# A change to a kernel

A Trainium2 kernel in raw Bass for eight cores. Each change is traced through the code before it is run; then its result is given, and at the end why.

## The reference

~~~python
import math
import numpy as np
import jax
import jax.numpy as jnp
from jax import lax
D_MODEL = 1024
BATCH = 8
SEQ = 2048
DEPTH = 1
CHUNK = 64
HEAD_DIM = 64
D_FF = 2816
EPS = 1e-6
NEG_INF = -1e30
H_A = 8
KV_A = 2
G_A = H_A // KV_A
WINDOW_A = 128
BACK_A = WINDOW_A // CHUNK
H_B = 8
BACK_B = 8
REL_CLIP = 128
N_REL = 2 * REL_CLIP + 1
QA = H_A * HEAD_DIM
KVA = KV_A * HEAD_DIM
QB = H_B * HEAD_DIM
D_IN = QA + 2 * KVA + 3 * QB
SPLITS = (QA, QA + KVA, QA + 2 * KVA, QA + 2 * KVA + QB, QA + 2 * KVA + 2 * QB)
D_MIX = QA + QB
N_MOD = 9
kernel_name = "hybrid_chunk_causal_swa_sink_relbias_macaron"
def rms_norm(x, g):
    x32 = x.astype(jnp.float32)
    y = x32 * lax.rsqrt(jnp.mean(x32 * x32, axis=-1, keepdims=True) + EPS)
    return y.astype(x.dtype) * g
def swiglu(h, w_gate, w_up, w_down):
    return (jax.nn.silu(h @ w_gate) * (h @ w_up)) @ w_down
def chunk_band(t, n_back):
    b, s, h, d = t.shape
    n = s // CHUNK
    tc = t.reshape(b, n, CHUNK, h, d)
    tp = jnp.pad(tc, ((0, 0), (n_back, 0), (0, 0), (0, 0), (0, 0)))
    return jnp.concatenate([tp[:, j:j + n] for j in range(n_back + 1)], axis=2)
def band_distance(n_back):
    i = jnp.arange(CHUNK, dtype=jnp.int32)[:, None]
    j = jnp.arange((n_back + 1) * CHUNK, dtype=jnp.int32)[None, :]
    return n_back * CHUNK + i - j
def band_valid(n_chunks, n_back):
    kc = (jnp.arange(n_chunks, dtype=jnp.int32)[:, None] - n_back
          + jnp.arange((n_back + 1) * CHUNK, dtype=jnp.int32)[None, :] // CHUNK)
    return kc >= 0
def band_attention(q, k_band, v_band, bias, valid, sink):
    scale = q.shape[-1] ** -0.5
    s = jnp.einsum('bnqhgd,bnshd->bnhgqs', q, k_band).astype(jnp.float32) * scale
    s = jnp.where(valid[None, :, None, None, None, :], s + bias[None, None], NEG_INF)
    if sink is None:
        p = jax.nn.softmax(s, axis=-1)
    else:
        sk = sink.astype(jnp.float32)[None, None, :, :, None, None]
        m = jnp.maximum(jnp.max(s, axis=-1, keepdims=True), sk)
        e = jnp.exp(s - m)
        p = e / (jnp.sum(e, axis=-1, keepdims=True) + jnp.exp(sk - m))
    return jnp.einsum('bnhgqs,bnshd->bnqhgd', p.astype(v_band.dtype), v_band)
def alibi_slopes(n_heads):
    return jnp.asarray(np.array([2.0 ** (-8.0 * (i + 1) / n_heads) for i in range(n_heads)], dtype=np.float32))
def hybrid_mixer(h, w_in, b_in, sinks_a, rel_bias_b, g_grp_a, g_grp_b, w_out, b_out):
    b, s, _ = h.shape
    n = s // CHUNK
    proj = h @ w_in + b_in
    qa, ka, va, qb, kb, vb = jnp.split(proj, SPLITS, axis=-1)
    qa = qa.reshape(b, n, CHUNK, KV_A, G_A, HEAD_DIM)
    ka_band = chunk_band(ka.reshape(b, s, KV_A, HEAD_DIM), BACK_A)
    va_band = chunk_band(va.reshape(b, s, KV_A, HEAD_DIM), BACK_A)
    dist_a = jnp.abs(band_distance(BACK_A)).astype(jnp.float32)
    bias_a = (-alibi_slopes(H_A)[:, None, None] * dist_a[None]).reshape(KV_A, G_A, CHUNK, -1)
    oa = band_attention(qa, ka_band, va_band, bias_a, band_valid(n, BACK_A),
                        sinks_a.reshape(KV_A, G_A)).reshape(b, s, QA)
    qb = qb.reshape(b, n, CHUNK, H_B, 1, HEAD_DIM)
    kb_band = chunk_band(kb.reshape(b, s, H_B, HEAD_DIM), BACK_B)
    vb_band = chunk_band(vb.reshape(b, s, H_B, HEAD_DIM), BACK_B)
    rel_idx = jnp.clip(band_distance(BACK_B), -REL_CLIP, REL_CLIP) + REL_CLIP
    bias_b = rel_bias_b.astype(jnp.float32)[:, rel_idx][:, None]
    ob = band_attention(qb, kb_band, vb_band, bias_b, band_valid(n, BACK_B), None).reshape(b, s, QB)
    y = jnp.concatenate([rms_norm(oa, g_grp_a), rms_norm(ob, g_grp_b)], axis=-1)
    return y @ w_out + b_out
def sandwich(x, y_fn, g_pre, g_post, shift, scale, gate, weight):
    h = rms_norm(x, g_pre) * (1.0 + scale[:, None, :]) + shift[:, None, :]
    y = rms_norm(y_fn(h), g_post)
    return x + weight * gate[:, None, :] * y
def setup_inputs(seed: int = 0) -> dict:
    key = jax.random.key(seed)
    ks = jax.random.split(key, 32)
    f32 = jnp.float32
    def w(k, shape, fan_in, mult=1.0):
        return jax.random.normal(k, shape, f32) * (mult * fan_in ** -0.5)
    def gain(k, n):
        return 1.0 + 0.05 * jax.random.normal(k, (DEPTH, n), f32)
    def bias(k, n):
        return 0.02 * jax.random.normal(k, (DEPTH, n), f32)
    return {
        "x": jax.random.normal(ks[0], (BATCH, SEQ, D_MODEL), f32),
        "c": jax.random.normal(ks[1], (BATCH, D_MODEL), f32),
        "w_ada": w(ks[2], (DEPTH, D_MODEL, N_MOD * D_MODEL), D_MODEL, 0.3),
        "b_ada": bias(ks[3], N_MOD * D_MODEL),
        "g_pre_ffn1": gain(ks[4], D_MODEL),
        "w_gate1": w(ks[5], (DEPTH, D_MODEL, D_FF), D_MODEL),
        "w_up1": w(ks[6], (DEPTH, D_MODEL, D_FF), D_MODEL),
        "w_down1": w(ks[7], (DEPTH, D_FF, D_MODEL), D_FF),
        "g_post_ffn1": gain(ks[8], D_MODEL),
        "g_pre_mix": gain(ks[9], D_MODEL),
        "w_in": w(ks[10], (DEPTH, D_MODEL, D_IN), D_MODEL),
        "b_in": bias(ks[11], D_IN),
        "sinks_a": jax.random.normal(ks[12], (DEPTH, H_A), f32),
        "rel_bias_b": 0.5 * jax.random.normal(ks[13], (DEPTH, H_B, N_REL), f32),
        "g_grp_a": gain(ks[14], QA),
        "g_grp_b": gain(ks[15], QB),
        "w_out": w(ks[16], (DEPTH, D_MIX, D_MODEL), D_MIX),
        "b_out": bias(ks[17], D_MODEL),
        "g_post_mix": gain(ks[18], D_MODEL),
        "g_pre_ffn2": gain(ks[19], D_MODEL),
        "w_gate2": w(ks[20], (DEPTH, D_MODEL, D_FF), D_MODEL),
        "w_up2": w(ks[21], (DEPTH, D_MODEL, D_FF), D_MODEL),
        "w_down2": w(ks[22], (DEPTH, D_FF, D_MODEL), D_FF),
        "g_post_ffn2": gain(ks[23], D_MODEL),
    }
def reference(x, c, w_ada, b_ada, g_pre_ffn1, w_gate1, w_up1, w_down1, g_post_ffn1,
              g_pre_mix, w_in, b_in, sinks_a, rel_bias_b, g_grp_a, g_grp_b, w_out, b_out,
              g_post_mix, g_pre_ffn2, w_gate2, w_up2, w_down2, g_post_ffn2):
    bsz = c.shape[0]
    for l in range(DEPTH):
        mod = (jax.nn.silu(c) @ w_ada[l] + b_ada[l]).reshape(bsz, N_MOD, D_MODEL)
        x = sandwich(x, lambda h: swiglu(h, w_gate1[l], w_up1[l], w_down1[l]),
                     g_pre_ffn1[l], g_post_ffn1[l], mod[:, 0], mod[:, 1], mod[:, 2], 0.5)
        x = sandwich(x, lambda h: hybrid_mixer(h, w_in[l], b_in[l], sinks_a[l], rel_bias_b[l],
                                               g_grp_a[l], g_grp_b[l], w_out[l], b_out[l]),
                     g_pre_mix[l], g_post_mix[l], mod[:, 3], mod[:, 4], mod[:, 5], 1.0)
        x = sandwich(x, lambda h: swiglu(h, w_gate2[l], w_up2[l], w_down2[l]),
                     g_pre_ffn2[l], g_post_ffn2[l], mod[:, 6], mod[:, 7], mod[:, 8], 0.5)
    return x
~~~

## The kernel

This version passes the check below. Parts that the changes do not touch are left out, as marked.

~~~python
import numpy as np
from contextlib import ExitStack
import concourse.bass as bass
import concourse.mybir as mybir
from concourse.bass_utils import run_bass_kernel_spmd
F32 = mybir.dt.float32
BF16 = mybir.dt.bfloat16
AF = mybir.ActivationFunctionType
ALU = mybir.AluOpType
D = 1024
SEQ = 2048
DFF = 2816
NJ = DFF // 128
TPH = 8
NSLOT = 3
NFIRST = 7
EPS = 1e-6
NEGM = -30000.0
ENGS = ('pe', 'act', 'dve', 'pool', 'sp')
EST = {'pe': 0.2, 'act': 0.62, 'dve': 0.68, 'pool': 0.6, 'sp': 0.1}
LAT = 0.2
class Sched:
    def __init__(self):
        self.ops = {e: [] for e in ENGS}
        self.cnt = {}
        self.last_w = {}
        self.readers = {}
        self.known = {e: {} for e in ENGS}
        self.reg_prev = {}
        self.reg_cur = {}
        self.restart()
    def restart(self):
        self.t = {e: 0.0 for e in ENGS}
        self.tdma = 0.0
        self.tw = {}
        self.tr = {}
    def avail(self, eng, reads, writes):
        t = 0.0
        for k in list(reads) + list(writes):
            e, f = self.tw.get(k, (eng, 0.0))
            t = max(t, f + (0.0 if e == eng else LAT))
        for k in writes:
            for e, f in self.tr.get(k, {}).items():
                t = max(t, f + (0.0 if e == eng else LAT))
        return t
    def model(self, eng, reads, writes, dma, cost):
        t0 = max(self.t[eng], self.avail(eng, reads, writes))
        if dma is None:
# ... lines 49 to 64 left out
    def phase(self, region):
        prev = self.reg_prev.setdefault(region, {})
        cur = self.reg_cur.setdefault(region, {})
        if cur:
            self.reg_prev[region] = dict(cur)
            self.reg_cur[region] = {}
    def _need(self, eng, ev, needs):
        key, val = ev
        if self.known[eng].get(key, 0) >= val:
            return
        if needs.get(key, 0) < val:
            needs[key] = val
    def op(self, eng, fn, reads=(), writes=(), dma=None, regions=(), cost=None):
        self.model(eng, reads, writes, dma, cost)
        needs = {}
        own = ('E', eng)
        for r in reads:
            ev = self.last_w.get(r)
            if ev is not None:
                if eng == 'pe' and ev[0] == own:
                    continue
                self._need(eng, ev, needs)
        strict = eng != 'pe'
        for w in writes:
            ev = self.last_w.get(w)
            if ev is not None and (strict or ev[0] != own):
                self._need(eng, ev, needs)
            for ev in self.readers.get(w, ()):
                if strict or ev[0] != own:
                    self._need(eng, ev, needs)
        for rg in regions:
            for k, v in self.reg_prev.get(rg, {}).items():
                if k != own:
                    self._need(eng, (k, v), needs)
        for k, v in needs.items():
            self.known[eng][k] = v
        if dma is None:
            key, inc = own, 1
        else:
            key, inc = ('D', dma), 16
        val = self.cnt.get(key, 0) + inc
        self.cnt[key] = val
        ev = (key, val)
        for w in writes:
            self.last_w[w] = ev
            self.readers[w] = []
        for r in reads:
            lst = self.readers.setdefault(r, [])
            lst[:] = [e for e in lst if e[0] != key]
            lst.append(ev)
        for rg in regions:
            cur = self.reg_cur.setdefault(rg, {})
            cur[key] = max(cur.get(key, 0), val)
        self.ops[eng].append((sorted(needs.items(), key=str), fn, key, inc))
        return ev
def _win_perm():
    QA0, KA0, VA0, QB0, KB0, VB0 = 0, 512, 640, 768, 1280, 1792
    idx = []
    for g in range(4):
        for kv in range(2):
            h = kv * 4 + g
            idx += list(range(QA0 + h * 64, QA0 + (h + 1) * 64))
    idx += list(range(QB0, QB0 + 512)) + list(range(KB0, KB0 + 512)) + list(range(VB0, VB0 + 512))
    idx += list(range(KA0, KA0 + 128)) + list(range(VA0, VA0 + 128))
    return np.array(idx, dtype=np.int64)
HORDER = [0, 1, 2, 3, 4, 5, 6, 7]
# ... lines 131 to 151 left out
def build_nc(stage=3, dbg=False):
    nc = bass.Bass("TRN2", target_bir_lowering=False)
    def din(name, shape, dt=F32):
        return nc.dram_tensor(name, list(shape), dt, kind="ExternalInput")
# ... lines 156 to 174 left out
    out_d = nc.dram_tensor("out", [SEQ, D], F32, kind="ExternalOutput").ap()
    ggd = nc.dram_tensor("gg_rows", [3, 8, 128], F32, kind="Internal").ap()
    es = ExitStack()
    def sb(name, shape, dt):
        return es.enter_context(nc.sbuf_tensor(name, list(shape), dt))
    X = sb("X", [128, TPH, D], F32)
    HT = sb("HT", [128, 8, 1024], BF16)
    R1 = sb("R1", [128, 11264], F32)
    R2 = sb("R2", [128, 11264], F32)
    RING = sb("RING", [128, NSLOT, 8, 512], BF16)
    KAP = sb("KAP", [128, 512], BF16)
    KBP = sb("KBP", [128, 4, 512], BF16)
    VAP = sb("VAP", [128, 4, 130], BF16)
    VBP = sb("VBP", [128, 4, 520], BF16)
    GG = sb("GG", [128, 1024], F32)
    EA = sb("EA", [128, 2, 8, 128], BF16)
    EB = sb("EB", [128, 4, 8, 128], BF16)
    QPX = sb("QPX", [128, 1024], BF16)
    XH = sb("XH", [128, 2, 1024], F32)
    SG = sb("SG", [128, 2, 512], F32)
    COLA = sb("COLA", [128, 80], F32)
    COLB = sb("COLB", [128, 69], F32)
    MODT = COLA[:, 0:72]
    GMOD = sb("GMOD", [128, 3, 8], F32)
    IDENT = sb("IDENT", [128, 128], F32)
    IDENTB = sb("IDENTB", [128, 128], BF16)
    YB = sb("YB", [128, 1024], BF16)
    GC = sb("GC", [128, 8], F32)
    SC = sb("SC", [128, 8], BF16)
    NHALF = sb("NHALF", [128, 2], F32)
    EXPS = sb("EXPS", [128, 8], F32)
    EPSC = sb("EPSC", [128, 1], F32)
    SINK = sb("SINK", [128, 8], F32)
    ST = sb("ST", [128, 128], F32)
    BHL = sb("BHL", [128, 1664], BF16)
    ONES = sb("ONES", [128, 128], BF16)
    PSALL = es.enter_context(nc.psum_tensor("psall", [128, 8, 512], F32))
    PS = [PSALL[:, i, :] for i in range(8)]
    PSB = PSALL[:].bitcast(BF16)
    GT = YB[0:8, 0:256].bitcast(F32)
    JNK = SG[:].bitcast(BF16)[:, 0, :]
    VECA = R2[0:80, 2048:2176]
    VECB = R2[0:69, 2304:2432]
    BROW0 = R2[0:1, 0:1664]
    XHB = XH[:].bitcast(BF16)
    R1b = R1[:].bitcast(BF16)
    R2b = R2[:].bitcast(BF16)
    RINGF = RING[:].bitcast(F32).rearrange("p s k c -> p s (k c)")
    SG1B = SG[:].bitcast(BF16)[:, 1, :]
    WOUT = R1b[:, 14336:22528].rearrange("p (i k c) -> p i k c", i=2, c=512)
    ADAB = [(R1b[:, 3072:7168], range(6, 14), 0), (R1b[:, 11264:15360], range(0, 8), 1),
            (R1b[:, 7168:11264], range(14, 22), 0), (R1b[:, 18432:22528], range(14, 22), 1)]
    ADAB = [(a.rearrange("p (k c) -> p k c", c=512), [("AT", j, tb) for j in js]) for a, js, tb in ADAB]
    AT = R1b.rearrange("p (b j t) -> p b j t", b=2, t=512)
    R1R = ("R1lo", "R1hi")
    WD = R2b.rearrange("p (j t) -> p j t", t=1024)
    QAT = R2b[:, 0:4096].rearrange("p (g t) -> p g t", t=1024)
    QBT = R2b[:, 4096:8192].rearrange("p (g t) -> p g t", t=1024)
    KBT = R2b[:, 8192:12288].rearrange("p (g t) -> p g t", t=1024)
    KAT = R2b[:, 12288:13312]
    VA = R2b[:, 13312:14352].rearrange("p (t e) -> p t e", e=130)
    VB = R2b[:, 14352:18512].rearrange("p (t e) -> p t e", e=520)
    NPT = 6
    PT = [R1b[:, 11264 + i * 512:11264 + (i + 1) * 512] for i in range(NPT)]
    QAP = [R2b[:, 18512 + i * 1024:18512 + (i + 1) * 1024].rearrange("p (a g q) -> p a g q", a=2, g=4) for i in range(2)]
    QBP = [v.rearrange("p (h q) -> p h q", q=128) for v in (R2b[:, 20560:21584], QPX[:])]
    S = Sched()
    stcol = [0]
    def newst(n=1):
        c = stcol[0]
        if c + n > 128:
            c = 0
        stcol[0] = c + n
        return c
    ring_items = []
    ring_state = {'issued': 0, 'cycle': 0}
    ring_slot = []
    ring_free = [True] * 8 + [False] * 2
    def ring_pump():
        while ring_state['issued'] < len(ring_items):
            i = ring_state['issued']
            slot = ring_slot[i]
            if not ring_free[slot]:
                return
            ring_free[slot] = False
            dst, src = ring_items[i](slot)
            S.op('pool', (lambda e, dst=dst, src=src: e.dma_start(out=dst, in_=src)),
                 writes=[("ring", slot)] + slot_keys(slot), dma=("ring", slot),
                 regions=("R2",) if NSLOT <= slot < 8 else ())
            ring_state['issued'] = i + 1
            for fn in ring_after.pop(i, ()):
                fn()
    ring_after = {}
    def slot_keys(slot):
        if slot < 8:
            return []
        return ADAB[slot - 6][1]
    def ring_keys(i):
        assert ring_state['issued'] > i, (i, ring_state)
        return [("ring", ring_slot[i])] + slot_keys(ring_slot[i])
    def ring_release(i):
        ring_free[ring_slot[i]] = True
        ring_pump()
    def rbuf(slot):
        if slot < NSLOT:
            return RING[:, slot, :, :]
        if slot >= 8:
            return ADAB[slot - 6][0]
        return R2b[:, (slot - NSLOT) * 4096:(slot - NSLOT + 1) * 4096].rearrange("p (k c) -> p k c", c=512)
    def full(src):
        return lambda slot: (rbuf(slot), src)
    def part256(src):
        return lambda slot: (RING[:, slot, :, 0:256], src)
    def xpair(src):
        return lambda slot: (RINGF[:, slot, :].rearrange("p (a d) -> p a d", a=2), src)
    def plan_half(hf):
        plan = {}
        def add(tag, item, slot=None):
            plan[tag] = len(ring_items)
            ring_items.append(item)
            if slot is None:
                slot = ring_state['cycle']
                ring_state['cycle'] = (slot + 1) % NSLOT
            ring_slot.append(slot)
        def ada(i, hh, slot=None):
            add(("ada", i, hh), full(wada_d[2 * i + hh]), slot)
        for g in range(11):
            if hf == 0 and g in (8, 9):
                for n in ((0, 1, 2, 3) if g == 8 else (4, 5)):
                    ada(2 + n // 2, n % 2, 8 + n % 2)
            add(("gu", 0, g), full(wgu_d[0][g]), g if hf == 0 and 3 <= g < 8 else None)
        if hf == 0:
            for n in range(8):
                ada(5 + n // 2, n % 2)
        for tag, i in ((("win", 4, 0), 4), (("win", 3, 0), 3), (("win", 0), 0), (("win", 1), 1), (("win", 2), 2),
                       (("win", 4, 1), 4), (("win", 3, 1), 3)):
            add(tag, part256(win4_d) if i == 4 else full(win_d[i]))
        for g in range(11):
            add(("gu", 1, g), full(wgu_d[1][g]))
        for g in range(NFIRST):
            add(("gu", 1, g + 11), full(wgu_d[1][g]))
        if hf == 0:
# ... lines 317 to 321 left out
    def ps_key(i):
        return ("ps", i)
    def dma_sp(out, in_, writes, reads=(), ch=None, regions=()):
        S.op('sp', lambda e: e.dma_start(out=out, in_=in_), reads=reads, writes=writes,
             dma=ch, regions=regions)
    def x_load(t, r0, reads=()):
        dma_sp(X[:, t, :], x_d[r0:r0 + 128, :], [("X", t)], reads=reads, ch=("x", t))
    def x_first(ts):
        for t in ts:
            S.op('pool', (lambda e, t=t: e.dma_start(out=X[:, t, :], in_=x_d[t * 128:(t + 1) * 128, :])),
                 writes=[("X", t)], dma=("xf", t))
    def setup_weights():
        x_first(range(4))
        for n, (i, hh) in enumerate(((1, 0), (1, 1), (0, 0), (0, 1))):
            S.op('pool', (lambda e, n=n, i=i, hh=hh: e.dma_start(out=ADAB[n][0], in_=wada_d[2 * i + hh])),
                 writes=[("adab", n)] + ADAB[n][1],
                 dma=("adab", n))
    def setup():
        dma_sp(IDENT[:], ident_d, [("ident",)], ch=("c", 0))
# ... lines 341 to 372 left out
    MASK = QPX[:, 0:512]
    def load_tables():
        for i, (dst, src, key) in enumerate(((MASK, maskB_d, ("qbp", 1)),
                                             (EB[:].rearrange("p a h q -> p (a h q)"), rbT_d, ("eb",)),
                                             (EA[:].rearrange("p a h q -> p (a h q)"), biasA_d, ("ea",)))):
            S.op('pool', (lambda e, dst=dst, src=src: e.dma_start(out=dst, in_=src)), writes=[key], dma=("tab", i))
    def table_op(ty):
        S.op('dve', lambda e: e.scalar_tensor_tensor(
            out=EB[:, ty, :, :], in0=EB[:, ty, :, :], scalar=8.0,
            in1=MASK[:, ty * 128:(ty + 1) * 128].unsqueeze(1).broadcast_to([128, 8, 128]),
            op0=ALU.mult, op1=ALU.add), reads=[("qbp", 1), ("eb",)], writes=[("eb",)])
    def ada_mm(lhs, keys, i, hh):
        bank = 7
        def fn(e):
            ins = None
            for cc in range(4):
                for k in range(8):
                    ins = e.matmul(PS[bank][:, cc:cc + 1], lhsT=lhs[:, k, cc * 128:(cc + 1) * 128],
                                   rhs=SC[:, k:k + 1], start=(k == 0), stop=(k == 7))
            return ins
# ... lines 393 to 397 left out
    def ada_item(i, hh):
        idx = plans[0][("ada", i, hh)]
        ada_mm(rbuf(ring_slot[idx]), ring_keys(idx), i, hh)
        ring_release(idx)
    def make_gmod(s):
        S.op('dve', lambda e: e.scalar_tensor_tensor(out=GMOD[:, s, :], in0=MODT[:, (3 * s + 1) * 8:(3 * s + 1) * 8 + 8],
                                                     scalar=1.0, in1=COLB[:, 8 * s:8 * s + 8],
                                                     op0=ALU.add, op1=ALU.mult),
             reads=[("modt", 3 * s + 1, 0), ("modt", 3 * s + 1, 1), ("colb",)], writes=[("gmod", s)])
    def make_gg(s, wgt):
        gi = 3 * s + 2
        S.op('dve', lambda e: e.scalar_tensor_tensor(out=GC[:], in0=MODT[:, gi * 8:gi * 8 + 8], scalar=wgt,
                                                     in1=COLB[:, 24 + 8 * s:32 + 8 * s], op0=ALU.mult, op1=ALU.mult),
             reads=[("modt", gi, 0), ("modt", gi, 1), ("colb",)], writes=[("gc",)])
        S.op('pe', lambda e: e.transpose(out=PS[7][0:8, 0:128], in_=GC[:], identity=IDENT[:]),
             reads=[("gc",), ("ident",)], writes=[ps_key(7)])
        S.op('dve', lambda e: e.tensor_copy(out=GT, in_=PS[7][0:8, 0:128]), reads=[ps_key(7)], writes=[("yb", 0)])
        dma_sp(ggd[s], GT, [("ggd", s)], reads=[("yb", 0)], ch=("ggd", s))
    def load_gg(s):
        dma_sp(GG[:], ggd[s].rearrange("a b -> (a b)").partition_broadcast(128), [("gg",)],
               reads=[("ggd", s)], ch=("gg",))
    XBUF = [(XHB[:, 0, 0:1024], [("xh", 0)]), (XHB[:, 1, 0:1024], [("xh", 1)]),
            (YB[:], [("yb", 0), ("yb", 1)]), (SG1B, [("sg", 1)])]
    def rstd_act(c, c3):
        c2 = newst(1)
        S.op('act', lambda e: e.activation(out=ST[:, c2:c2 + 1], in_=ST[:, c:c + 1], func=AF.Sqrt, bias=EPSC[:, 0:1], scale=1.0),
             reads=[("st", c), ("epsc",)], writes=[("st", c2)])
        S.op('dve', lambda e: e.reciprocal(out=ST[:, c3:c3 + 1], in_=ST[:, c2:c2 + 1]),
             reads=[("st", c2)], writes=[("st", c3)])
    def rstd(c, c3, n=1):
        k0 = [("st", c + i) for i in range(n)]
        k1 = [("st", c3 + i) for i in range(n)]
        S.op('pool', lambda e: e.tensor_scalar(out=ST[:, c3:c3 + n], in0=ST[:, c:c + n], scalar1=EPS, scalar2=None, op0=ALU.add),
             reads=k0, writes=k1, cost=0.35)
        S.op('pool', lambda e: e.tensor_tensor(out=ST[:, c3:c3 + n], in0=ST[:, c3:c3 + n], in1=NHALF[:, 0:n], op=ALU.pow),
             reads=k1 + [("nhalf",)], writes=k1)
    def front(src, keys, xb, root=None):
        front_scale(src, keys, xb, front_square(src, keys, root or rstd))
    def front_square(src, keys, root=rstd):
        c = newst(1)
        c3 = newst(1)
        S.op('act', lambda e: e.activation(out=JNK[:], in_=src, func=AF.Square, scale=1.0 / 32, accum_out=ST[:, c:c + 1]),
             reads=keys, writes=[("sg", 0), ("st", c)], cost=1.25)
        root(c, c3)
        return c3
    def front_scale(src, keys, xb, c3):
        dst, dkeys = XBUF[xb]
        S.op('dve', lambda e: e.tensor_scalar(out=dst, in0=src, scalar1=ST[:, c3:c3 + 1], scalar2=None, op0=ALU.mult),
             reads=keys + [("st", c3)], writes=dkeys, cost=0.7)
    def mod_evac(s, k, dst, psrc, pkey, wkeys, on_act):
        rd = [pkey, ("gmod", s), ("modt", 3 * s, 0), ("modt", 3 * s, 1)]
        sh = MODT[:, 3 * s * 8 + k:3 * s * 8 + k + 1]
        if on_act:
            S.op('act', lambda e: e.activation(out=dst, in_=psrc, func=AF.Identity, bias=sh, scale=GMOD[:, s, k:k + 1]),
                 reads=rd, writes=wkeys, cost=0.38)
        else:
            S.op('dve', lambda e: e.tensor_scalar(out=dst, in0=psrc, scalar1=GMOD[:, s, k:k + 1], scalar2=sh,
                                                  op0=ALU.mult, op1=ALU.add),
                 reads=rd, writes=wkeys, cost=0.28)
    def back(s, t, xb, bank, split=True):
        src, skeys = XBUF[xb]
        where = lambda k: (bank + 1, (k - 4) * 128) if split and k >= 4 else (bank, k * 128)
        def fn(e):
            ins = None
            for k in range(8):
                bk, c0 = where(k)
                ins = e.transpose(out=PSB[:, bk, c0:c0 + 128], in_=src[:, k * 128:(k + 1) * 128],
                                  identity=IDENTB[:])
            return ins
        S.op('pe', fn, reads=skeys + [("identb",)], writes=[ps_key(bank)] + ([ps_key(bank + 1)] if split else []), cost=0.65)
        for k in range(8):
            bk, c0 = where(k)
            mod_evac(s, k, HT[:, k, t * 128:(t + 1) * 128], PSB[:, bk, c0:c0 + 128], ps_key(bk),
                     [("HT", t, k)], bk != bank)
    def start_block(s):
        for t in range(4):
            src, skeys = XBUF[t]
            front(X[:, t, :], [("X", t)], t, rstd_act)
            def fn(e, t=t, src=src):
                ins = None
                for k in range(8):
                    ins = e.transpose(out=PSB[:, k // 2, (k % 2) * 512 + t * 128:(k % 2) * 512 + (t + 1) * 128],
                                      in_=src[:, k * 128:(k + 1) * 128], identity=IDENTB[:])
                return ins
            S.op('pe', fn, reads=skeys + [("identb",)], writes=[ps_key(b) for b in range(4)])
    def start_block_evac(s):
        for k in range(8):
            mod_evac(s, k, HT[:, k, 0:512], PSB[:, k // 2, (k % 2) * 512:(k % 2) * 512 + 512], ps_key(k // 2),
                     [("HT", t, k) for t in range(4)], (k // 2) % 2 == 1)
    def postnorm_residual(t, b0, b1, final, hf):
        assert b1 == b0 + 1
        c, c3 = post_square(b0, b1)
        post_gate(t, b0, b1, c)
        post_add(t, final, hf, c3)
    def post_square(b0, b1):
        c = newst(1)
        c3 = newst(1)
        S.op('act', lambda e: e.activation(out=JNK.rearrange("p (a b) -> p a b", a=2), in_=PSALL[:, b0:b0 + 2, :],
                                           func=AF.Square, scale=1.0 / 32, accum_out=ST[:, c:c + 1]),
             reads=[ps_key(b0), ps_key(b1)], writes=[("sg", 0), ("st", c)], cost=1.25)
        rstd(c, c3)
        return c, c3
    def post_gate(t, b0, b1, c):
        xb = t % 2
        S.op('dve', lambda e: e.tensor_tensor(
            out=XH[:, xb, :].rearrange("p (a b) -> p a b", a=2), in0=PSALL[:, b0:b0 + 2, :],
            in1=GG[:].rearrange("p (a b) -> p a b", a=2), op=ALU.mult),
            reads=[ps_key(b0), ps_key(b1), ("gg",), ("st", c)], writes=[("xh", xb)], cost=1.25)
    def post_add(t, final, hf, c3):
        xb = t % 2
        S.op('dve', lambda e: e.scalar_tensor_tensor(
            out=X[:, t, :], in0=XH[:, xb, :], scalar=ST[:, c3:c3 + 1], in1=X[:, t, :], op0=ALU.mult, op1=ALU.add),
            reads=[("X", t), ("xh", xb), ("st", c3)], writes=[("X", t)], cost=1.25)
        if final:
            r0 = (hf * TPH + t) * 128
            dma_sp(out_d[r0:r0 + 128, :], X[:, t, :], writes=[], reads=[("X", t)], ch=("o", t))
            if hf == 0:
                x_load(t, (TPH + t) * 128)
    def gu_order(n):
        o = [(g, jj, 0) for g in range(n) for jj in range(2)] + [(g, jj, 1) for g in range(n) for jj in range(2)]
        return o + [(g, jj, tb) for g in range(n, 11) for jj in range(2) for tb in range(2)]
    def wd_piece(f, g):
        S.op('pool', lambda e: e.dma_start(out=WD[:, 2 * g:2 * g + 2, :], in_=wd_d[f][g]),
             writes=[("wd", g)] + ([("ring", NSLOT + g // 2)] if g < 10 else []), dma=("wd", g), regions=("R2",))
    def gu_phase(hf, f, order, hooks, after_g, wd_at):
        plan = plans[hf]
        if f == 0:
            for r in R1R:
                S.phase(r)
            if hf == 1:
                S.phase("R2")
        for q in wd_at.get(-1, ()):
            wd_piece(f, q)
        last = {}
        for i, (g, jj, tb) in enumerate(order):
            last[g] = i
        for i, (g, jj, tb) in enumerate(order):
            for h in hooks.get(i, ()):
                h()
            idx = plan[("gu", f, g)]
            g = g % 11
            rb = rbuf(ring_slot[idx])
            j = g * 2 + jj
            bG = (i % 3) * 2
            bU = bG + 1
            sgi = i % 2
            def fn(e, rb=rb, jj=jj, tb=tb, bG=bG, bU=bU):
                ins = None
                for k in range(8):
                    e.matmul(PS[bG][:], lhsT=rb[:, k, jj * 128:(jj + 1) * 128],
                             rhs=HT[:, k, tb * 512:(tb + 1) * 512], start=(k == 0), stop=(k == 7))
                for k in range(8):
                    ins = e.matmul(PS[bU][:], lhsT=rb[:, k, 256 + jj * 128:256 + (jj + 1) * 128],
                                   rhs=HT[:, k, tb * 512:(tb + 1) * 512], start=(k == 0), stop=(k == 7))
                return ins
            S.op('pe', fn, reads=ring_keys(idx) + [("HT", tb * 4 + tt, k) for tt in range(4) for k in range(8)],
                 writes=[ps_key(bG), ps_key(bU)], regions=("R2",) if NSLOT <= ring_slot[idx] < 8 else ())
            S.op('act', (lambda e, bG=bG, sgi=sgi: e.activation(out=SG[:, sgi, :], in_=PS[bG][:], func=AF.Silu)),
                 reads=[ps_key(bG)], writes=[("sg", sgi)])
            S.op('dve', (lambda e, bU=bU, sgi=sgi, j=j, tb=tb: e.tensor_tensor(
                out=AT[:, tb, j, :], in0=SG[:, sgi, :], in1=PS[bU][:], op=ALU.mult)),
                reads=[("sg", sgi), ps_key(bU)], writes=[("AT", j, tb)], regions=(R1R[tb],))
            g = order[i][0]
            if last[g] == i:
                ring_release(idx)
                for q in wd_at.get(g, ()):
                    wd_piece(f, q)
                for h in after_g.get(g, ()):
                    h()
    def down_phase(hf, final, before_post, after_post):
        for t in range(TPH):
            banks = (0, 1) if t % 2 == 0 else (2, 3)
            for hh in range(2):
                bk = banks[hh]
                if t == 0 and hh == 0:
                    for g in range(11):
                        def fn(e, t=t, hh=hh, bk=bk, g=g):
                            ins = None
                            for j in (2 * g, 2 * g + 1):
                                ins = e.matmul(PS[bk][:], lhsT=AT[:, t // 4, j, (t % 4) * 128:(t % 4 + 1) * 128],
                                               rhs=WD[:, j, hh * 512:(hh + 1) * 512], start=(j == 0), stop=(j == NJ - 1))
                            return ins
                        S.op('pe', fn, reads=[("AT", 2 * g, 0), ("AT", 2 * g + 1, 0), ("wd", g)],
                             writes=[ps_key(bk)], regions=R1R + ("R2",))
                    continue
                def fn(e, t=t, hh=hh, bk=bk):
                    ins = None
                    for j in range(NJ):
                        ins = e.matmul(PS[bk][:], lhsT=AT[:, t // 4, j, (t % 4) * 128:(t % 4 + 1) * 128],
                                       rhs=WD[:, j, hh * 512:(hh + 1) * 512], start=(j == 0), stop=(j == NJ - 1))
                    return ins
                S.op('pe', fn, reads=[("AT", j, t // 4) for j in range(NJ)] + [("wd", g) for g in range(11)],
                     writes=[ps_key(bk)], regions=R1R + ("R2",))
            before_post(t)
            postnorm_residual(t, banks[0], banks[1], final, hf)
            after_post(t)
    def mixer(hf):
# ... lines 595 to 599 left out
        def evac_T(dst, bank, bcol, wkey):
            i = ev_i[0]
            ev_i[0] += 1
            if i % 2 == 0:
                S.op('act', lambda e: e.activation(out=dst, in_=PS[bank][:], func=AF.Identity,
                                                   bias=COLB[:, bcol:bcol + 1], scale=1.0),
                     reads=[ps_key(bank), ("colb",)], writes=[wkey], regions=("R2",))
            else:
                S.op('dve', lambda e: e.tensor_scalar(out=dst, in0=PS[bank][:], scalar1=COLB[:, bcol:bcol + 1],
                                                      scalar2=None, op0=ALU.add),
                     reads=[ps_key(bank), ("colb",)], writes=[wkey], regions=("R2",))
        def proj_T(tag, g, dst3, gi, bcol, name, tb, bank):
            idx = plan[tag]
            slot = ring_slot[idx]
            def fn(e):
                ins = None
                for k in range(8):
                    ins = e.matmul(PS[bank][:], lhsT=RING[:, slot, k, g * 128:(g + 1) * 128],
                                   rhs=HT[:, k, tb * 512:(tb + 1) * 512], start=(k == 0), stop=(k == 7))
                return ins
            S.op('pe', fn, reads=ring_keys(idx) + [("HT", tb * 4 + tt, k) for tt in range(4) for k in range(8)],
                 writes=[ps_key(bank)], cost=1.73)
            dst = dst3[:, gi, tb * 512:(tb + 1) * 512] if gi is not None else dst3[:, tb * 512:(tb + 1) * 512]
            evac_T(dst, bank, bcol, (name, gi, tb))
        def proj_V(tag, t, bank):
            idx = plan[tag]
            slot = ring_slot[idx]
            def fn(e):
                for k in range(8):
                    e.matmul(PS[bank][:], lhsT=HT[:, k, t * 128:(t + 1) * 128], rhs=RING[:, slot, k, 0:512],
                             start=(k == 0), stop=False)
                return e.matmul(PS[bank][:], lhsT=ONES[:, :], rhs=BHL[:, 0:512], start=False, stop=True)
            S.op('pe', fn, reads=ring_keys(idx) + [("HT", t, k) for k in range(8)] + [("ones",), ("bhi",), ("blo",)],
                 writes=[ps_key(bank)], cost=1.95)
            S.op('act', lambda e: e.copy(out=VB[:, t, :].rearrange("p (h e) -> p h e", e=65)[:, :, 0:64],
                                         in_=PS[bank][:].rearrange("p (h d) -> p h d", d=64)),
                 reads=[ps_key(bank)], writes=[("VB", t)], regions=("R2",))
        def proj_VA(tag, t, bank):
            idx = plan[tag]
            slot = ring_slot[idx]
            def fn(e):
                for k in range(8):
                    e.matmul(PS[bank][:, 0:128], lhsT=HT[:, k, t * 128:(t + 1) * 128],
                             rhs=RING[:, slot, k, 128:256], start=(k == 0), stop=False)
                return e.matmul(PS[bank][:, 0:128], lhsT=ONES[:, :], rhs=BHL[:, 512:640], start=False, stop=True)
# ... lines 645 to 683 left out
            def fn(e):
                ins = None
                for k in range(8):
                    ins = e.matmul(PS[bank][:], lhsT=RING[:, slot, k, part * 256 + jj * 128:part * 256 + (jj + 1) * 128],
                                   rhs=HT[:, k, 0:512], start=(k == 0), stop=(k == 7))
                return ins
# ... lines 690 to 703 left out
        def ht_keys(ts):
            return [("HT", t, k) for t in ts for k in range(8)]
# ... lines 706 to 726 left out
        for m in range(TPH):
            M = hf * TPH + m
# ... lines 729 to 733 left out
        NU = len(units)
        SBANKS = (0, 1, 5)
        tyB = {0: 0, -1: 1, -2: 2, -3: 2, -4: 3}
        def kv_src(m, koff):
            mk = m + koff
            if mk >= 0:
                ka = KAT[:, mk * 128:(mk + 1) * 128]
                kb = lambda j: KBT[:, j, mk * 128:(mk + 1) * 128]
                kk = [("KAT", None, mk // 4)], [("KBT", j, mk // 4) for j in range(4)], [("VA", mk), ("vaones",)], [("VB", mk), ("vbones",)]
                return ka, kb, VA[:, mk, :], VB[:, mk, :], kk
            pk = 4 + mk
            ka = KAP[:, pk * 128:(pk + 1) * 128]
            kb = lambda j: KBP[:, j, pk * 128:(pk + 1) * 128]
            return ka, kb, VAP[:, pk, :], VBP[:, pk, :], [[("kvp", i)] for i in range(4)]
        def pads(m):
            qb_ = m % 2
            tl = slice(m * 128, (m + 1) * 128)
            qbv = QBP[qb_].rearrange("p (j r) q -> p j r q", r=2)
            for r in range(2):
                rows = slice(r * 64, r * 64 + 64)
                S.op('dve', (lambda e, r=r, rows=rows: e.tensor_copy(out=QAP[qb_][rows, r, :, :], in_=QAT[rows, :, tl])),
                     reads=[("QAT", g, m // 4) for g in range(4)], writes=[("qap", qb_)], regions=("R2",), cost=0.27)
                S.op('dve', (lambda e, r=r, rows=rows: e.tensor_copy(out=qbv[rows, :, r, :], in_=QBT[rows, :, tl])),
                     reads=[("QBT", g, m // 4) for g in range(4)], writes=[("qbp", qb_)], regions=("R2",), cost=0.27)
        def s_deps(u):
            m, kind, a, ko, x, n = units[u]
            kk = kv_src(m, ko)[4]
            return kk[0 if kind == "A" else 1] + [("qap" if kind == "A" else "qbp", m % 2)], [ps_key(SBANKS[u % 3])]
        def pv_deps(u):
            m, kind, a, ko, x, n = units[u]
            kk = kv_src(m, ko)[4]
            h0 = (8 if kind == "B" else 0) + 4 * a
            return kk[2 if kind == "A" else 3] + [("pt", u % NPT)], [ps_key(2 + i // 7) for i in (h0, h0 + 3)]
# ... lines 767 to 773 left out
                def fn(e):
                    e.matmul(PS[sb_][:], lhsT=IDENTB[:], rhs=EA[:, ko + 1, a * 4:(a + 1) * 4, :].rearrange("p h q -> p (h q)"),
                             start=True, stop=False)
                    return e.matmul(PS[sb_][:], lhsT=ka, rhs=QAP[qb_][:, a, :, :].rearrange("p g q -> p (g q)"),
                                    start=False, stop=True)
                rd = kk[0] + [("qap", qb_), ("ea",), ("identb",)]
            else:
                def fn(e):
                    ins = e.matmul(PS[sb_][:], lhsT=IDENTB[:],
                                   rhs=EB[:, tyB[ko], a * 4:(a + 1) * 4, :].rearrange("p h q -> p (h q)"),
                                   start=True, stop=False)
                    for jj in range(2):
                        j = a * 2 + jj
                        ins = e.matmul(PS[sb_][:, jj * 256:(jj + 1) * 256], lhsT=kb(j),
                                       rhs=QBP[qb_][:, 2 * j:2 * j + 2, :].rearrange("p h q -> p (h q)"),
                                       start=False, stop=(jj == 1))
                    return ins
# ... lines 791 to 797 left out
        def oslot(i, m):
            bank = 2 + i // 7
            first = (m, bank) not in started
            started.add((m, bank))
            return bank, (i % 7) * 65, first
# ... lines 803 to 807 left out
            def fn(e):
                ins = None
                for i in range(4):
                    bk, c, st_ = slots[i]
                    rhs = va[:, a * 65:(a + 1) * 65] if kind == "A" else vb[:, (4 * a + i) * 65:(4 * a + i + 1) * 65]
                    ins = e.matmul(PS[bk][:, c:c + 65], lhsT=PT[pi][:, i * 128:(i + 1) * 128], rhs=rhs, start=st_,
                                   stop=False, skip_group_check=True)
                return ins
# ... lines 816 to 840 left out
        def o_norm(m, v):
            yb = m % 2
            c3 = newst(2)
            for grp in range(2):
                S.op('act', (lambda e, grp=grp: e.activation(out=JNK[:, 0:512], in_=XH[:, yb, grp * 512:(grp + 1) * 512],
                                                             func=AF.Square, scale=512.0 ** -0.5,
                                                             accum_out=ST[:, c3 + grp:c3 + grp + 1])),
                     reads=[("xh", yb)], writes=[("sg", 0), ("st", c3 + grp)], cost=0.85)
            c5 = newst(2)
            rstd(c3, c5, 2)
            v["o"] = c5
        def o_scale(m, v):
            yb = m % 2
            c5 = v["o"]
            for grp in range(2):
                S.op('dve', (lambda e, grp=grp: e.tensor_scalar(out=YB[:, grp * 512:(grp + 1) * 512],
                                                                in0=XH[:, yb, grp * 512:(grp + 1) * 512],
                                                                scalar1=ST[:, c5 + grp:c5 + grp + 1], scalar2=None,
                                                                op0=ALU.mult)),
                     reads=[("xh", yb), ("st", c5 + grp)], writes=[("yb", grp)], cost=0.5)
        def tail_a(m, bank):
            def fn(e):
                ins = None
                for k in range(8):
                    ins = e.transpose(out=PSB[:, bank, k * 128:(k + 1) * 128],
                                      in_=YB[:, k * 128:(k + 1) * 128], identity=IDENTB[:])
                return ins
# ... lines 868 to 873 left out
        def tail_b(m):
            hold[0] = True
            for hh in range(2):
                def fn2(e, hh=hh):
                    for k in range(8):
                        e.matmul(PS[6 + hh][:], lhsT=HT[:, k, m * 128:(m + 1) * 128], rhs=WOUT[:, hh, k, :],
                                 start=(k == 0), stop=False)
                    return e.matmul(PS[6 + hh][:], lhsT=ONES[:, :], rhs=BHL[:, 640 + hh * 512:640 + (hh + 1) * 512],
                                    start=False, stop=True)
                S.op('pe', fn2, reads=[("wo", hh)] + [("HT", m, k) for k in range(8)] + [("ones",), ("bhi",), ("blo",)],
                     writes=[ps_key(6 + hh)], regions=("R1hi",), cost=1.95)
        def back2(m):
            back(2, m, m % 2, 6)
        chains = {}
        hold = [False]
# ... lines 889 to 891 left out
        def first_free(banks):
            return min(banks, key=lambda b: S.avail('pe', [], [ps_key(b)]))
# ... lines 894 to 899 left out
            def sq():
                v["q"], v["p"] = post_square(6, 7)
            def gate():
                post_gate(m, 6, 7, v["q"])
                hold[0] = False
            def fsq():
                v["f"] = front_square(X[:, m, :], fx)
# ... lines 907 to 917 left out
        def can_run(m):
            steps = chains[m]
            if steps[0][0] == 'pe' and hold[0]:
                return False
            return m - 1 not in chains or len(chains[m - 1]) <= len(steps) - 2
        def run_step(m):
            chains[m].pop(0)[2]()
            if not chains[m]:
                del chains[m]
                ready.add(m)
        def step_time(m):
            eng, deps, fn = chains[m][0]
            return S.avail(eng, *deps())
        def run_due():
            for m in sorted(chains):
                while m in chains and can_run(m) and chains[m][0][0] != 'pe':
                    if step_time(m) > max(S.t[chains[m][0][0]], S.t['pe']) + 0.05:
                        break
                    run_step(m)
        def source(u):
            for lst, ok in ((early, True), (mid, True), (gus, 3 in ready)):
                if not ok:
                    return None
                while lst and lst[0][0] is None:
                    lst.pop(0)[2]()
                if lst:
                    return lst
            return None
        def chunk(lst):
            idx, keys, fn = lst.pop(0)
            if lst is gus:
                gpos[1] += 1
            fn(first_free(cbanks))
            while lst and lst[0][0] is None:
                lst.pop(0)[2]()
            if late[0]:
                wdq[0] += 1
                if wdq[0] % 2 == 0 and wdq[0] <= 16:
                    wd_piece(1, wdq[0] // 2 - 1)
        def finish_until(mm):
            while any(m <= mm for m in chains):
                run_step([m for m in sorted(chains) if can_run(m)][0])
        pend = []
        first = {}
        for x, un in enumerate(units):
            first.setdefault(un[0], x)
        pads(0)
        pads4 = False
        ngu = 4 * NFIRST
        gpos = [None, 0]
        saved = False
        u = 0
        while u < NU or pend or chains:
            run_due()
            m = units[u][0] if u < NU else TPH
            if hf == 0 and not saved and not early and not mid:
                saved = True
                save_kv()
            if not pads4 and not early and u >= first[3]:
                pads4 = True
                pads(4)
            if u >= NU and not pend and not late[0]:
                late[0] = True
                S.phase("R2")
                cbanks[:] = [0, 1, 5, 2, 3, 4]
            cand = []
            for c in sorted(chains):
                if can_run(c) and chains[c][0][0] == 'pe':
                    cand.append((step_time(c), 0, lambda c=c: run_step(c)))
            if pend:
                def pv():
                    w = pend.pop(0)
                    if pv_unit(w):
                        mm = units[w][0]
                        finish_until(mm - 2)
                        finalize(mm)
                        chain(mm)
# ... lines 995 to 997 left out
                def su():
                    s_unit(u)
                    pend.append(u)
# ... lines 1001 to 1004 left out
            if lst and (late[0] or not hold[0]) and ring_state['issued'] > lst[0][0]:
                t = S.avail('pe', ring_keys(lst[0][0]) + lst[0][1], [ps_key(first_free(cbanks))])
                prio = 3
                if lst is gus and u < NU:
                    if gpos[1] < ngu * (u - gpos[0]) / (NU - gpos[0]):
                        prio = 1.5
                    elif gpos[1] >= ngu:
                        t += 0.8
                cand.append((t, prio, lambda: chunk(lst)))
# ... lines 1014 to 1029 left out
        load_gg(2)
        o = [(g, jj, 1) for g in range(NFIRST, NFIRST + 3) for jj in range(2)]
        o += [(10, jj, tb) for jj in range(2) for tb in range(2)]
        return o + [(g + 11, jj, 1) for g in range(NFIRST) for jj in range(2)]
    def save_kv():
        for i, (dst, src, keys) in enumerate((
                (KAP[:], KAT[:, 512:1024], [("KAT", None, 1)]),
                (KBP[:], KBT[:, :, 512:1024], [("KBT", j, 1) for j in range(4)]),
                (VAP[:], VA[:, 4:8, :], [("VA", t) for t in range(4, 8)] + [("vaones",)]),
                (VBP[:], VB[:, 4:8, :], [("VB", t) for t in range(4, 8)] + [("vbones",)]))):
            dma_sp(dst, src, [("kvp", i)], reads=keys, ch=("kv", i), regions=("R2",))
    wd_late = {7: [8], 8: [9], 9: [10]}
    def first_tiles():
        for t in range(4, 7):
            front(X[:, t, :], [("X", t)], t - 4, rstd_act)
    def hooks_first():
        def h1():
            back(0, 4, 0, 6)
            front(X[:, 7, :], [("X", 7)], 0, rstd_act)
        def gates():
            make_gg(0, 0.5)
            load_gg(0)
        a = {1: [h1], 2: [lambda: back(0, 5, 1, 6)], 3: [lambda: back(0, 6, 2, 6)], 4: [lambda: back(0, 7, 0, 6)]}
        for n, i in enumerate((12, 13, 17, 18, 22, 23)):
            a[i] = [lambda n=n: ada_item(2 + n // 2, n % 2)]
        a[11] = [lambda: wd_piece(0, 10)]
        a[14] = [gates]
        a[24] = [lambda: make_gmod(1)]
        return a
    def down_mix(hf):
        def before(t):
            if hf != 0:
                return
            ada_item(5 + t // 2, t % 2)
            if t == 1:
                make_gg(1, 1.0)
            if t == 5:
                make_gmod(2)
            if t == 7:
                make_gg(2, 0.5)
            if 3 <= t < 7:
                table_op(t - 3)
        def after(t):
            if t < TPH - 1:
                front(X[:, t, :], [("X", t)], t % 2)
            if t >= 1:
                back(1, t - 1, (t - 1) % 2, 4)
        down_phase(hf, False, before, after)
    def down_final(hf):
        def after(t):
            if hf != 0:
                return
            idx = plans[0][("xp", t // 2)]
            src = RINGF[:, ring_slot[idx], (t % 2) * 1024:(t % 2) * 1024 + 1024]
            front(src, ring_keys(idx), 2 + t % 2)
            if t % 2 == 1:
                ring_release(idx)
            if t >= 1:
                back(0, t - 1, 2 + (t - 1) % 2, 4)
        down_phase(hf, True, lambda t: None, after)
    wd_plain = {-1: [0]}
    for q in range(10):
        wd_plain[q] = [q + 1]
    setup_weights()
    setup()
    S.phase("R2")
    ring_after[plans[0][("gu", 0, 1)]] = [lambda: x_first(range(4, TPH))]
    ring_pump()
    start_block(0)
    for n, (i, hh) in enumerate(((1, 0), (1, 1), (0, 0), (0, 1))):
        ada_mm(ADAB[n][0], [("adab", n)] + ADAB[n][1], i, hh)
        if n == 1:
            make_gmod(0)
    ring_free[8] = ring_free[9] = True
    ring_pump()
    start_block_evac(0)
    first_tiles()
    for hf in range(2):
        if hf == 0:
            gu_phase(0, 0, gu_order(7), hooks_first(), {10: [load_tables]},
                     {5: [0], 6: [1, 2, 3], 7: [4, 5, 6, 7], 8: [8, 9]})
        else:
            gu_phase(1, 0, gu_order(2), {1: [lambda: back(0, 7, 3, 6)]}, {}, wd_plain)
        down_mix(hf)
        rest = mixer(hf)
        gu_phase(hf, 1, rest, {}, {}, wd_late)
        down_final(hf)
        if hf == 0:
            load_gg(0)
    sem_keys = sorted(S.cnt.keys(), key=str)
    sems = {}
    for i, k in enumerate(sem_keys):
        sems[k] = es.enter_context(nc.semaphore(f"s{i}"))
    def run_engine(e, name):
        for needs, fn, key, inc in S.ops[name]:
            for k, v in needs:
                e.wait_ge(sems[k], v)
            ins = fn(e)
            ins.then_inc(sems[key], inc)
        if name == 'sp':
            for k in sem_keys:
                e.wait_ge(sems[k], S.cnt[k])
    with nc.Block() as block:
        @block.tensor
        def _(e):
            run_engine(e, 'pe')
        @block.scalar
        def _(e):
            run_engine(e, 'act')
        @block.vector
        def _(e):
            run_engine(e, 'dve')
        @block.gpsimd
        def _(e):
            run_engine(e, 'pool')
        @block.sync
        def _(e):
            run_engine(e, 'sp')
    es.close()
    return nc
_NC_CACHE = {}
# ... lines 1151 to 1161 left out
        idx = np.clip(q_ - s_ - koff * 128, -128, 128) + 128
        for slot, h in enumerate(HORDER):
# ... lines 1164 to 1169 left out
    def cols(w, n):
        return np.ascontiguousarray(w.reshape(8, 128, w.shape[1] // n, n).transpose(2, 1, 0, 3))
    def gu(a, b):
        return np.ascontiguousarray(np.concatenate([cols(f(inp[a])[0], 256), cols(f(inp[b])[0], 256)], axis=3))
    def down(a):
        return np.ascontiguousarray(f(inp[a])[0].reshape(11, 2, 128, 1024).transpose(0, 2, 1, 3))
# ... lines 1176 to 1195 left out
def kernel(stage=3, **inputs):
    in_maps = _prep_inputs(inputs)
    if stage not in _NC_CACHE:
        _NC_CACHE[stage] = build_nc(stage)
    nc = _NC_CACHE[stage]
    res = run_bass_kernel_spmd(nc, in_maps, core_ids=list(range(8)))
    out = np.stack([np.asarray(r["out"], dtype=np.float32) for r in res.results], axis=0)
    return out
~~~

## The check

Each version is built for the chip and then run in the instruction-level simulator with its race detector on. The run must end, and the outputs must be finite and agree with the reference within bounds. A version can fail by a data race, a semaphore race, a deadlock, NaN or inf, wrong values, a read of memory that it has not written, or a refusal by the build. The simulator fills memory that was never written with NaN and refuses most reads of bytes that still belong to an earlier tile. The race detector takes semaphore waits and drains, with what follows from them, as order. Queue order serves between TensorE's matmuls and transposes, except in the row-tile case below; on another engine it does not order a compute instruction's write after an earlier compute instruction's read, whatever the distance. It also counts as data races, when nothing orders them, two engines on one PSUM bank and 32-partition quadrant, reads included; two matmuls from different row tiles of one tiling mode into one bank and quadrant; and two Pool instructions in which different Q7 cores both read or both write the same 16 partitions, the cores being counted from each operand's start partition. A wait on an engine's compute instruction covers its earlier compute instructions. Most reads of SBUF or PSUM bytes last written under another tensor's name are refused, padding included.

## Change 1, to the kernel above

~~~diff
--- before.py
+++ after.py
@@ -963,7 +963,7 @@
             first.setdefault(un[0], x)
         pads(0)
         pads4 = False
-        ngu = 4 * NFIRST
+        ngu = 3 * NFIRST
         gpos = [None, 0]
         saved = False
         u = 0
@@ -1109,7 +1109,7 @@
             gu_phase(0, 0, gu_order(7), hooks_first(), {10: [load_tables]},
                      {5: [0], 6: [1, 2, 3], 7: [4, 5, 6, 7], 8: [8, 9]})
         else:
-            gu_phase(1, 0, gu_order(2), {1: [lambda: back(0, 7, 3, 6)]}, {}, wd_plain)
+            gu_phase(1, 0, gu_order(2), {3: [lambda: back(0, 7, 3, 6)]}, {}, wd_plain)
         down_mix(hf)
         rest = mixer(hf)
         gu_phase(hf, 1, rest, {}, {}, wd_late)
~~~

### Trace

1. Hunk one: `ngu = 4 * NFIRST` becomes `ngu = 3 * NFIRST`, so 28 becomes 21. It touches the priority and time offset of "gus" chunks in the mixer's scheduling loop. Hunk two: in the half-1 call of `gu_phase`, the hook `back(0, 7, 3, 6)` moves from key 1 to key 3. It touches XBUF[3] (SG1B, key ("sg",1)), PSUM banks 6 and 7, and HT tile 7.

2. Uses of `ngu` in print: `if gpos[1] < ngu * (u - gpos[0]) / (NU - gpos[0]): prio = 1.5` and `elif gpos[1] >= ngu: t += 0.8`. Both only shape a candidate's sort tuple. Does any list length come from it? The gus list is built in left-out lines, and the printed `ngu` assignment sits after them, so it cannot size them unless lines 1014 to 1029 use it. The return of `mixer` uses NFIRST, not `ngu`. Those unseen lines are not guessed at.

3. Does a different emission order break an order? Every operation goes through `S.op`, which computes waits from last writer and readers at emission, so reordered chunks still get their waits. Ring order: a chunk is taken only if `ring_state['issued'] > lst[0][0]`, and chunks leave in list order. With 21 the chunks past 21 get t+0.8 while u < NU; they still run after u reaches NU, when the `elif` is not entered. The loop condition `u < NU or pend or chains` can end with gus left over, handled or not in the left-out lines 1014 to 1029, exactly where 28 could also leave some. The late phase calls `chunk`, which issues `wd_piece` up to wdq 16; fewer early chunks means more late ones, so piece count is a question only for the remaining lines. The `wd_late` pieces 8 to 10 are separate.

4. Hunk two by hand. `gu_order(2)` gives i=0 (0,0,0), i=1 (0,1,0), i=2 (1,0,0), i=3 (1,1,0), i=4 (0,0,1), and so on. Tile 7 belongs to tb=1 (tiles 4 to 7), first read at i=4 through `("HT", tb * 4 + tt, k)`. The hook at i=3 is emitted before the i=3 matmul, thus before i=4. HT tile 7 is written in time for its reader.

5. What about the source? Tile 7 in `down_final(0)`: `front(src, ring_keys(idx), 2 + t % 2)` with t=7 writes XBUF[3] = `SG1B`, which is `SG[:].bitcast(BF16)[:, 1, :]`, bytes of SG[:,1,:], under key ("sg",1). In the gu loop `sgi = i % 2`, and the Silu writes `SG[:, sgi, :]` with key ("sg", sgi). At i=1, sgi=1: the activation writes SG[:,1,:] from bank bG=2.

6. Before the change, hook at i=1 runs before the i=1 body, so the transpose of SG1B is emitted while SG[:,1] still holds tile 7's normalized x; the Silu at i=1 then waits on that reader. After the change, i=1's Silu is emitted first, waits on the `front_scale` write, and overwrites SG1B with fp32 silu values for (0,1,0). The hook at i=3 then transposes SG1B viewed as bf16.

7. Is it a race? `back` reads skeys [("sg",1)], last written by the act Silu at i=1, so the pe waits on it; the DVE product at i=1 is only another reader. At i=3 the Silu writes after the hook, waiting on the transpose. All ordered; bytes are written, under the same tensor SG. Banks 6 and 7 are outside the gu banks 0 to 5, and `ps_key` covers them. No race, no unwritten read.

8. The data: silu fp32 words split into bf16 halves. The high half is a truncated silu value; the low half is arbitrary mantissa bits, which as bf16 can be huge, or NaN/inf where exponent bits 7 to 14 are all ones, about 1 in 256. SG[:,1,:] is 128x512 words, so about 65536 low halves give roughly 256 NaN or inf patterns, if the low bits look uniform. The Silu output is fp32 from the engine, which the Trainium skill states computes in FP32 internally, so low bits are populated.

9. The transpose moves them, `mod_evac` scales them into HT bf16, and gate/up matmuls at i=4 onward contract over all k: NaN in any HT column poisons that token across AT, then down output, X and `out`. A NaN appears on the way on HT tile 7, half 1. Even without one, values near 1e38 would overflow.

10. Ranking: the scheduling hunk is closed by `S.op` waits. The hook fault is certain on every schedule, value-level, with no earlier race. Forecast: NaN or inf arises in tile 7 of the second half; plain wrong values are the second choice.

Verdict before the run: it produces NaN or inf (chance of passing: 3 in 100).

### Result

The version produced NaN or inf.

~~~text
NonfiniteError: psall has 36 nan elements, 0.2197265625%
~~~

## Trying a fix

Steps 6 to 8 found the fault. The message fits `mod_evac` reading one 128 by 128 bf16 block of `psall`: 36 of 16384 is 0.2197265625%. Step 8's rate, on the low halves only, predicts about 32. Tile 7 needs a buffer no Silu writes; `XBUF[0]` keeps the later hook.

~~~diff
--- before.py
+++ after.py
@@ -1082,5 +1082,5 @@
             idx = plans[0][("xp", t // 2)]
             src = RINGF[:, ring_slot[idx], (t % 2) * 1024:(t % 2) * 1024 + 1024]
-            front(src, ring_keys(idx), 2 + t % 2)
+            front(src, ring_keys(idx), 0 if t == TPH - 1 else 2 + t % 2)
             if t % 2 == 1:
                 ring_release(idx)
@@ -1110,5 +1110,5 @@
                      {5: [0], 6: [1, 2, 3], 7: [4, 5, 6, 7], 8: [8, 9]})
         else:
-            gu_phase(1, 0, gu_order(2), {3: [lambda: back(0, 7, 3, 6)]}, {}, wd_plain)
+            gu_phase(1, 0, gu_order(2), {3: [lambda: back(0, 7, 0, 6)]}, {}, wd_plain)
         down_mix(hf)
         rest = mixer(hf)
~~~

Tile 7's scaled rows now wait in `XBUF[0]`. Its key ("xh", 0) is last used by the t = 6 residual, and is next written by `post_gate` at t = 0 of `down_mix(1)`, which waits for the transpose. HT tile 7 is still written before its reader at i = 4. No space is added. The remaining risk is `ngu` at 21, whose schedule passes through left-out lines and may hide a second fault; a pass is expected. Chance of passing: 90 in 100.

The patched version passed the check.

The run confirms that tile 7 survives in `XBUF[0]` until the hook at key 3, and that `ngu` at 21 passes beside it; neither hunk was run alone, and the patched version was not run on a chip. The patch cures the fault: the Silu of `gu_phase` writes only `SG`, never `XH`, and the patch adds no order at the hook itself. The change is kept whole. It gives up only a free `XBUF[0]` between the halves.

## Why change 1 failed

A wait orders accesses but does not keep contents. `S.op` takes its waits from the operations already emitted, so a reader emitted after an overwrite waits for the overwrite and reads its bytes. By the code, a chip would transpose the same overwritten bytes and be harmed too (not run).

The trace in hindsight. The right cause was reached before the run. Steps 5 and 6 decided it, and both hold: `XBUF[3]` shares its bytes with the i=1 Silu, and key 3 comes after that Silu. The count in the message supports step 8's guess of uniform low bits. Step 9 followed the NaN on to HT and `out`; the run caught it earlier, in `psall`. Steps 2 and 3 left the `ngu` hunk partly on unprinted lines; the patched version keeps 21 and passes, which settles that doubt for the check.

To carry over. When a hook that consumes a buffer is moved later in a loop, list every write the loop makes to those bytes, aliases included, between the old position and the new one: tracked waits order the overwrite but do not preserve the data.
